# A change to a kernel

A Trainium2 kernel in raw Bass. Each change is traced through the code before it is run; then its result is given, and at the end why.

## The inputs

From the reference program:

~~~python
D_MODEL = 1024
BATCH = 1
SEQ = 256
DEPTH = 2
CHUNK = 64
HEAD_DIM = 64
D_POOL = D_MODEL // 4
POOL_WINDOWS = (2, 4, 8, 16)
N_POOL_GROUPS = len(POOL_WINDOWS)
POOL_GROUP = D_POOL // N_POOL_GROUPS
D_CHUNK = 3 * D_MODEL // 8
N_CHUNK_HEADS = D_CHUNK // HEAD_DIM
LEFT_CHUNKS = 8
BAND = (LEFT_CHUNKS + 1) * CHUNK
REL_CLIP = 128
D_SB = D_MODEL - D_POOL - D_CHUNK
N_SB_HEADS = D_SB // HEAD_DIM
SB_BLOCK = 128
D_IN = D_POOL + 3 * D_CHUNK + 3 * D_SB
D_FF = ((8 * D_MODEL // 3 + 127) // 128) * 128
N_EXPERTS = 8
TOP_K = 2
D_FF_EXPERT = D_FF
N_DENSE = (DEPTH + 1) // 2
N_MOE = DEPTH // 2
ALPHA = (2.0 * DEPTH) ** 0.25
BETA = (8.0 * DEPTH) ** -0.25
LN_EPS = 1e-5
RMS_EPS = 1e-6
NEG_INF = -1e30
GRID_W = 64
BLOCK = 128
NA_HEADS = 8
NA_ROW_K = 8
NA_COL_K = 16
SW_Q_HEADS = 8
SW_KV_HEADS = 2
SW_WINDOW = 128
DIFF_HEADS = 4
N_BRANCH = 3
BRANCH_W = 512
D_FF_2 = 2816
ROPE_THETA = 10000.0
EPS = 1e-6
NEG = -1e30
A_W = NA_HEADS * HEAD_DIM
B_QW = SW_Q_HEADS * HEAD_DIM
def setup_inputs(seed=0):
    out = dict(first_inputs(seed))
    for name, value in second_inputs(seed + 1).items():
        if name != "x":
            out[name + "_2"] = value
    return out
def setup_inputs(seed=0):
    import zlib
    import numpy as np
    out = dict(_drawn_inputs(seed))
    spreads = {}
    factors = {'pool_scale': 3.155, 'sw_sink_2': 8.0, 'diff_lambda_k1_2': 4.998, 'ffn2_post_g_2': 2.706}
    for name, (base, spread) in spreads.items():
        noise = np.random.default_rng([zlib.crc32(name.encode()), seed]).standard_normal(out[name].shape)
        drawn = base * np.exp(spread * noise) if base else spread * noise
        out[name] = __import__('jax').numpy.asarray(drawn.astype(out[name].dtype))
    for name, factor in factors.items():
        out[name] = (out[name] * factor).astype(out[name].dtype)
    return out
~~~

## The kernel

This version passes the check below. Parts that the changes do not touch are left out, as marked.

~~~python
import math
from contextlib import ExitStack
import numpy as np
import concourse.bass as bass
from concourse import mybir
F32 = mybir.dt.float32
F32R = mybir.dt.float32r
I32 = mybir.dt.int32
U32 = mybir.dt.uint32
BF16 = mybir.dt.bfloat16
ALU = mybir.AluOpType
ACT = mybir.ActivationFunctionType
AX_X = mybir.AxisListType.X
P = 128
D = 1024
S = 256
TT = S // P
KD = D // P
HD = 64
N_LAYERS = 2
FF = 2816
FCH = 256
N_FCH = FF // FCH
N_EXPERTS = 8
# ... lines 25 to 32 left out
D_IN = 2560
# ... lines 34 to 43 left out
MIX = (("in", "qk0", 512, 0), ("in", "va", 512, 1024), ("in", "qk1", 512, 512), ("in", "kb", 256, 1536),
# ... lines 45 to 50 left out
UNITS = {"na": (1, 1, 1, ((2, 1), (2, 0), (2, 1), (2, 0), (2, 1), (2, 0), (2, 0), (2, 0))),
# ... lines 52 to 60 left out
CAUSAL = ("chunk", "sb")
# ... lines 62 to 65 left out
HALVES = {"chunk": (5, 1, 1, ((2, 1), (2, 0), (1, 1), (1, 0), (1, 0), (0, 0))),
          "sb": (0, 1, 2, ((1, 0), (0, 0), (0, 0), (0, 0), (0, 0), (0, 0)))}
SPLIT_AT = {"chunk": {0: 1, 3: 0, 4: 1, 5: 0}, "sb": {}}
HI_PARTS = {0: (0, 1), 3: (0,), 4: (1,), 5: (0,)}
LO_PARTS = {0: (0, 1), 4: (0,), 5: (1,)}
HI_PARTS_BEHIND = (1,)
# ... lines 72 to 77 stand in the diff
    chunk_mask = np.where(k // 64 <= q // 64, 0.0, NEG)[:, ::-1]
    sb_mask = np.where(k < q, 0.0, NEG)
    sw_mask = np.where(np.abs(q - k) <= 128, 0.0, NEG)
    c0 = np.clip(q % GRID_W - 8, 0, GRID_W - 16)
# ... lines 82 to 102 left out
class Chunk:
    def __init__(self, half, rest):
        self.half, self.rest = half, rest
    def at(self, base):
        return self.half * 2 + (self.rest + base)
    def turns(self, first):
        return self.half + (self.rest // 2 + first)
    def next(self, n=1):
        return Chunk(self.half, self.rest + n)
# ... lines 112 to 117 left out
def program(nc, a, out):
    with ExitStack() as ctx:
        def sb(name, shape, dt=F32):
            return ctx.enter_context(nc.sbuf_tensor(name, shape, dt))
        def sem(name):
            return ctx.enter_context(nc.semaphore(name))
        with nc.sbuf_tensor("x_hi", [P, TT, D], F32R) as x_hi, \
                nc.sbuf_tensor("kept", [P, 2 * FCH], F32) as _, \
                nc.sbuf_tensor("x_lo", [P, TT, D], F32R) as x_lo, \
                nc.sbuf_tensor("y_hi", [P, D], F32R) as y_hi, \
                nc.sbuf_tensor("y_lo", [P, D], F32R) as y_lo:
# ... lines 129 to 134 stand in the diff
        hi_a = sb("hi_a", [P, 2, 4096], F32R)
        lo_a = sb("lo_a", [P, 2, 4096], F32R)
        with nc.sbuf_tensor("mixb", [P, TT, 3072], F32) as mixb:
            pass
        with nc.sbuf_tensor("lo_b", [P, 2, 2048], F32R) as lo_b:
            pass
        raw_b = sb("raw_b", [P, 2, 2048])
        hi_b = sb("hi_b", [P, 2048], F32R)
        x = sb("x", [P, TT, D])
        uT_hi = sb("uT_hi", [P, KD, S], F32R)
        uT_lo = sb("uT_lo", [P, KD, S], F32R)
# ... lines 146 to 149 left out
        qkT = sb("qkT", [P, 2, 512])
        with nc.sbuf_tensor("lo_c", [P, 2048], F32R) as lo_c:
            pass
        sc = sb("sc", [P, 2, TT, S])
        pT = sb("pT", [P, 2, TT, S])
        bias = sb("bias", [P, 2, TT, S])
        mask = sb("mask", [P, TT, S])
        ident = sb("ident", [P, P])
        rope = sb("rope", [P, 2, TT, HD])
        pre_g = sb("pre_g", [P, 3 * N_LAYERS * KD])
        stat = sb("stat", [P, 256])
# ... lines 161 to 168 left out
        ss = stat[:, 0:8]
        rstd = stat[:, 8:16]
        sm = stat[:, 16:18]
        smb = stat[:, 204:206]
        ssb = stat[:, 200:202]
# ... lines 174 to 179 stand in the diff
        esink = stat[:, 48:56].rearrange("p (s t) -> p s t", t=TT)
        rsum = stat[:, 56:64].rearrange("p (s t) -> p s t", t=TT)
        logit = stat[:, 64:80].rearrange("p (t e) -> p t e", t=TT)
        top = stat[:, 80:82]
        rank = stat[:, 208:224].rearrange("p (t e) -> p t e", t=TT)
# ... lines 185 to 201 left out
        hi_c = x_hi[:, :, :].rearrange("p t d -> p (t d)")
        def centred(tt):
            return rows[:, 0, 512 + D * tt:512 + D * (tt + 1)]
        sums = rows[0:64, :, 0:512]
        def places(which):
            return tp[:, which // 2, 8 * which:8 * which + 8]
        def hot():
            return tp[:, 1, 0:S]
        def hot_opening():
            return acc[:, 2, 0:S]
        def pick(odd):
# ... lines 213 to 218 stand in the diff
        ext1 = a["rel_rows"]
        na_bias = nc.dram_tensor("na_bias", [NA_HEADS, S, S], F32, kind="Internal").ap()
        ext2 = a["rpb_rows"]
        x_rows = nc.dram_tensor("x_rows", [S, D], F32, kind="Internal").ap()
# ... lines 223 to 234 left out
        s_al = [sem("s_al0"), sem("s_al1")]
        s_bl = [sem("s_bl0"), sem("s_bl1")]
        s_ahi = sem("s_ahi")
        s_ahalf = sem("s_ahalf")
        s_alo = sem("s_alo")
# ... lines 240 to 243 left out
        s_bused = sem("s_bused")
        s_pp = sem("s_pp")
        s_ppa = sem("s_ppa")
        s_ppv = sem("s_ppv")
# ... lines 248 to 252 left out
        s_tlo = sem("s_tlo")
# ... lines 254 to 319 left out
        s_fill = sem("s_fill")
        s_fea = sem("s_fea")
        s_fev = sem("s_fev")
        s_rope = sem("s_rope")
# ... lines 324 to 329 stand in the diff
        def gain_rows():
            seq = []
            for i in range(N_LAYERS):
                seq += [a["pool_scale"][i], a["g_mix"][i], a["ln1_g"][i], a["ln1_b"][i], a["ln2_g"][i], a["ln2_b"][i]]
# ... lines 334 to 339 left out
        block = ctx.enter_context(nc.Block())
        def causal(tile, slot):
            return tile[:, slot, :, :].rearrange("p t k -> p (t k)")[:, 0:CAUSAL_W]
        def causal_part(tile, slot, tt):
# ... lines 344 to 360 stand in the diff
                for r in range(4):
                    both(a_side, b_side, Chunk(half, rest + r), e, r + 1, e, r)
                pairs = (N_FCH - 5) // 2 if following else (N_FCH - 5) // 2 - 1
                with eng.Fori(0, pairs) as i:
                    for r in range(2):
                        both(a_side, b_side, Chunk(i + half, rest + 4 + r), e, i * 2 + (r + 5), e, i * 2 + (r + 4))
                if not following:
                    for j in range(N_FCH - 3, N_FCH - 1):
                        both(a_side, b_side, Chunk(half, rest + j), e, j + 1, e, j)
                if following:
                    both(a_side, b_side, Chunk(half, rest + N_FCH - 1), following, 0, e, N_FCH - 1)
# ... lines 372 to 385 left out
        def units_in(kind, it):
            before, between, behind, items = UNITS[kind]
            return before + between + behind if it is None else sum(items[it])
        def halves_in(kind, it):
            before, between, behind, items = HALVES[kind]
# ... lines 391 to 397 left out
        def both(a_side, b_side, c, ea, ja, eb, jb):
            a_side(c.next(), ea, ja)
            b_side(c, eb, jb)
        evicted_at = {}
        @block.sync
        def _(sp):
# ... lines 404 to 424 left out
            def gate_up(weights, slot, e, j, gs=(0, 1)):
                for g in gs:
                    sp.dma_start(raw_a[:, slot, g * 2048:(g + 1) * 2048],
                                 weights[0][bass.ds(e * P, P), bass.ds(j * 4096 + g * 2048, 2048)]) \
                      .then_inc(s_al[slot], 16)
            def first(weights, j):
                sp.wait_ge(s_alo, n["a"] - 1)
                gate_up(weights, n["a"] % 2, 0, j)
                n["a"] += 1
            def ffn(weights, experts, earlier, ahead=None):
# ... lines 435 to 437 left out
                def side_a(c, e, j):
                    sp.wait_ge(s_alo, c.at(a0 + 1))
                    gate_up(weights, (a0 + c.rest) % 2, e, j)
                def side_b(c, e, j):
                    slot = (b0 + c.rest) % 2
                    if experts > 1:
                        sp.wait_ge(s_blo, c.at(b0))
                    else:
                        sp.wait_ge(s_bused, c.at(bu0 - 1))
                    sp.dma_start(raw_b[:, slot, :], weights[1][bass.ds(e * P, P), bass.ds(j * 2048, 2048)]) \
                      .then_inc(s_bl[slot], 16)
                def both(c, e, j, ea, ja):
                    if experts == 1:
                        side_a(c, ea, ja)
                        side_b(c, e, j)
                        return
                    sp.wait_ge(s_alofront, c.at(1))
                    gate_up(weights, (a0 + c.rest) % 2, ea, ja, (0,))
                    side_b(c, e, j)
                    sp.wait_ge(s_alo, c.at(a0 + 1))
                    gate_up(weights, (a0 + c.rest) % 2, ea, ja, (1,))
                def expert(e, half, odd, last):
# ... lines 460 to 464 left out
                    both(c, e, N_FCH - 3, e, N_FCH - 1)
                    if last:
                        n["a"] = a0 + experts * N_FCH
                    for r in range(2):
                        c = Chunk(half + 4, odd + 1 + r)
# ... lines 470 to 483 stand in the diff
                        expert(ep * 2 + 1, ep * N_FCH + 5, 1, False)
                    expert(experts - 2, (experts // 2 - 1) * N_FCH, 0, False)
                    expert(experts - 1, (experts // 2 - 1) * N_FCH + 5, 1, True)
# ... lines 487 to 519 left out
        def _(pe):
# ... lines 521 to 523 left out
            def split3(out_ap, l_hi, l_lo, r_hi, r_lo, start, stop):
                nc.tensor.matmul(out_ap, l_hi, r_hi, start=start, stop=False, skip_group_check=True)
                nc.tensor.matmul(out_ap, l_hi, r_lo, start=False, stop=False, skip_group_check=True)
                return nc.tensor.matmul(out_ap, l_lo, r_hi, start=False, stop=stop, skip_group_check=True)
# ... lines 528 to 550 left out
                    turn_tile(0, src, n["rows"] + 1, n["g"], n["lo"])
# ... lines 552 to 608 left out
                turn_tile(0, x, n["rows"] + 1, g, lo)
# ... lines 610 to 665 left out
            def ffn(experts, sparse=False, ahead=False):
# ... lines 667 to 689 left out
                def gate_up_turning(c, e, j):
# ... lines 691 to 693 left out
                    pe.wait_ge(s_ahi, c.at(a0 + 1))
                    pe.wait_ge(s_ppv, c.half * 4 + (2 * c.rest - 2 + ppv0))
# ... lines 696 to 704 left out
                    pe.wait_ge(s_alo, c.at(a0 + 1))
# ... lines 706 to 708 left out
                    mm.then_inc(s_pp, TT)
                def gate_up(c, e, j):
# ... lines 711 to 717 left out
                    pe.wait_ge(s_alo, c.at(a0 + 1))
# ... lines 719 to 721 left out
                    else:
                        pe.wait_ge(s_ppv, c.half * 4 + (2 * c.rest - opening + ppv0))
                    if sparse and isinstance(j, int) and j == 0:
                        pe.wait_ge(s_glo, e.index + 1)
                    wh = hi_a[:, slot, :].rearrange("p (g k n) -> p g k n", g=2, k=KD)
                    wl = lo_a[:, slot, :].rearrange("p (g k n) -> p g k n", g=2, k=KD)
                    for tt in range(tiles):
                        if opening and tt == 1:
                            turn(Chunk(c.half, c.rest - 1))
                        wait_tile(tt)
                        tile = e.odd if sparse else tt
# ... lines 733 to 747 stand in the diff
                    pe.wait_ge(s_tlo, c.at(lo0 + 1))
                def part(c, kk, tt, e, j, halves=(0, 1)):
                    slot = (b0 - 1 + c.rest) % 2
                    first = isinstance(j, int) and j == 0 and kk == 0 and (sparse or is_first(e))
                    last = isinstance(j, int) and j == N_FCH - 1 and kk == 1 and (sparse or experts == 1 or is_last(e))
                    bank = 2 * e.odd if sparse else 2 * tt
                    hb = hi_c if slot and not sparse or is_last_rows(e, j) and sparse else hi_b
                    k, ts = (slot, slice(kk * P, (kk + 1) * P)) if sparse else (2 * slot + kk,
# ... lines 756 to 762 left out
                def down_by_kind(c, e, j):
                    slot, bank = (b0 - 1 + c.rest) % 2, 2 * e.odd
                    first = isinstance(j, int) and j == 0
                    last = isinstance(j, int) and j == N_FCH - 1
                    pe.wait_ge(s_bhi, c.at(b0))
                    pe.wait_ge(s_thi, c.at(lo0 + 1))
# ... lines 769 to 773 left out
                    pe.wait_ge(s_blo, c.at(b0 + 1))
# ... lines 775 to 779 left out
                    pe.wait_ge(s_tlo, c.at(lo0 + 1))
# ... lines 781 to 786 left out
                def down(c, e, j):
                    if sparse:
                        return down_by_kind(c, e, j)
                    enter(c)
                    for kk in range(2):
# ... lines 792 to 797 stand in the diff
                        turn(Chunk(0, 0))
                def side_b(c, e, j):
                    if not sparse and isinstance(j, int) and j == 0 and is_first(e):
                        pe.wait_ge(s_accfree, n["acc"])
                    if experts == 1 and isinstance(j, int) and j == N_FCH - 2:
# ... lines 803 to 808 left out
                    if sparse and is_last(e) and isinstance(j, int) and j == N_FCH - 2:
# ... lines 810 to 812 left out
                        part(c, 1, 0, e, j).then_inc(s_bused, 1)
                        return
                    down(c, e, j).then_inc(s_bused, 1)
# ... lines 816 to 830 left out
                def tail(c, e, j):
# ... lines 832 to 847 left out
                    for tt in range(TT):
                        if experts == 1 and tt == 1:
                            part(Chunk(c.half, c.rest - 1), 1, 1, e, j - 1).then_inc(s_bused, 1)
                        for h in range(2):
                            part(c, 0, tt, e, j, (h,))
                            if ahead and tt == 1 and h == 1:
# ... lines 854 to 860 stand in the diff
                n["g"] += k
                n["lo"] += k
                n["pp"] += 2 * k
# ... lines 864 to 869 left out
            def attend(kind, src, between, behind, item):
# ... lines 871 to 886 left out
                def qk(m):
                    M = m0 + m
# ... lines 889 to 1025 left out
                def turn(src, c0, tt):
                    n["lo"] += 1
                    group([(kk * P, src[:, tt, c0 + kk * P:c0 + (kk + 1) * P]) for kk in range(4)],
                          (s_tlo, n["lo"]), 0)
                    n["g"] += 1
                    turned[tt] = n["lo"]
# ... lines 1032 to 1348 left out
        def _(act):
# ... lines 1350 to 1411 left out
            def split_y(odd):
                nc.scalar.activation(y_hi[:, :].rearrange("p (h c) -> p h c", h=2), acc[:, 2 * odd:2 * odd + 2, :],
                                     ACT.Copy).then_inc(s_yhi, 1)
# ... lines 1415 to 1417 left out
            def ffn(experts, final=False, sparse=False, scaled=False):
# ... lines 1419 to 1422 left out
                def hi_next(c, part):
                    if final and isinstance(c.half, int) and c.at(0) >= last - 1:
                        return
                    slot = (a1 + c.rest) % 2
                    if part == 0:
                        act.wait_ge(s_al[slot], c.turns(0) * 32 + (base[slot] + 32))
                    cs = slice(part * 2048, (part + 1) * 2048)
                    nc.scalar.activation(hi_a[:, slot, cs], raw_a[:, slot, cs], ACT.Copy) \
                      .then_inc((s_ahalf, s_ahi)[part], 1)
                def silu(c, which=range(tiles)):
                    for tt in which:
                        bank = c.rest % 2 if sparse else tt
                        act.wait_ge(s_pp, c.half * 4 + (2 * c.rest + tt + 1 + TT - tiles + pp0))
                        nc.scalar.activation(rows[:, tt, 0:FCH], pp[:, bank, 0:FCH], ACT.Silu,
                                             scale=pre_rstd[:, tt:tt + 1] if scaled else 1.0) \
                          .then_inc(s_ppa, TT // tiles)
                def hi_hidden(c):
                    slot = (b0 - 1 + c.rest) % 2
                    act.wait_ge(s_tps, c.at(g0 + 1))
                    ks = slice(slot, slot + 1) if sparse else slice(2 * slot, 2 * slot + 2)
                    nc.scalar.activation(hT_hi[:, ks, :].rearrange("p k s -> p (k s)"),
                                         tp[:, 0 if sparse else (g0 + c.rest) % 2, 0:tiles * S], ACT.Copy).then_inc(s_thi, 1)
                def hi_rows(c, dst):
                    slot = (b0 - 1 + c.rest) % 2
                    act.wait_ge(s_bl[slot], c.turns(0) * 16 + (base_b[slot] + 16))
                    nc.scalar.activation(dst[:, :], raw_b[:, slot, :], ACT.Copy).then_inc(s_bhi, 1)
                def last_rows(c):
                    act.wait_ge(s_bused, c.at(bu0 - 1))
                    hi_rows(c, hi_c if (b0 - 1 + c.rest) % 2 else hi_b)
                def down_side(c):
                    slot = (b0 - 1 + c.rest) % 2
                    if not sparse:
                        hi_hidden(c)
                    act.wait_ge(s_bused, c.at(bu0 if sparse else bu0 - 1))
# ... lines 1457 to 1462 stand in the diff
                    if scaled:
                        n["pre"] += 1
# ... lines 1465 to 1470 stand in the diff
                        hi_next(c, 0)
                        nc.scalar.activation(stat[:, 146:147], zcol, ACT.Square)
                        return
                    if sparse and is_last(e) and isinstance(j, int) and j == N_FCH - 2:
# ... lines 1475 to 1491 left out
                    if sparse and isinstance(j, int) and j == 0:
                        act.wait_ge(s_bused, c.at(bu0))
# ... lines 1494 to 1496 left out
                def tail(c, e, j):
                    if sparse:
                        for h in range(2):
# ... lines 1500 to 1506 stand in the diff
                    landed_b[(b0 - 1 + c) % 2] += 16
                n["bu"] += k - 1
                n["a"] += k
# ... lines 1510 to 1528 left out
            def soft_exp(m, kind):
                M = n["m0"] + m
# ... lines 1531 to 1534 left out
                for tt in range(TT):
                    dst = causal_part(sc, M % 2, tt) if kind in CAUSAL else sc[:, M % 2, tt, :]
# ... lines 1537 to 1545 left out
            def sb_sigmoids(m):
                M = n["m0"] + m
# ... lines 1548 to 1685 left out
                def turned(tt, k0, src):
                    n["g"] += 1
                    act.wait_ge(s_tps, n["g"])
                    nc.scalar.activation(uT_hi[:, k0:k0 + 4, tt * P:(tt + 1) * P],
                                         src.rearrange("p (k s) -> p k s", k=4), ACT.Copy).then_inc(s_thi, 1)
# ... lines 1691 to 1849 left out
        def _(dve):
            n = Tally()
            def link(ins):
                n["dve"] += 1
                ins.then_inc(s_dve, 1)
                dve.wait_ge(s_dve, n["dve"])
            def signal(s):
                dve.sem_inc(s, 1)
# ... lines 1858 to 1955 left out
            def ffn(experts, final=False, sparse=False, scaled=False):
# ... lines 1957 to 1963 left out
                def lo_next(c, part):
# ... lines 1965 to 1967 left out
                    dve.wait_ge((s_ahalf, s_ahi)[part], c.at((half0, a1)[part] + 1))
# ... lines 1969 to 1971 left out
                    if part:
                        ins.then_inc(s_alo, 1)
                    elif experts > 1:
                        ins.then_inc(s_alofront, 1)
                def hidden(c, e, which=range(tiles)):
                    for tt in which:
                        dve.wait_ge(s_ppa, c.half * 4 + (2 * c.rest + tt + 1 + TT - tiles + ppa0))
                        bank = c.rest % 2 if sparse else tt
                        o, s, u = rows[:, tt, FCH:2 * FCH], rows[:, tt, 0:FCH], pp[:, bank, FCH:2 * FCH]
                        if scaled:
                            ins = nc.vector.scalar_tensor_tensor(out=o, in0=s, scalar=pre_rstd[:, tt:tt + 1], in1=u,
                                                                 op0=ALU.mult, op1=ALU.mult)
                        elif experts == 1 or sparse:
                            ins = nc.vector.tensor_tensor(o, s, u, ALU.mult)
                        else:
                            ins = nc.vector.scalar_tensor_tensor(out=o, in0=s,
                                                                 scalar=gates[:, tt, bass.ds(e.index, 1)],
                                                                 in1=u, op0=ALU.mult, op1=ALU.mult)
                        ins.then_inc(s_ppv, TT // tiles)
                def turned(c):
                    slot = (b0 + c.rest) % 2
                    dve.wait_ge(s_thi, c.at(hi0 + 1))
                    ks = slice(slot, slot + 1) if sparse else slice(2 * slot, 2 * slot + 2)
                    nc.vector.tensor_tensor(hT_lo[:, ks, :].rearrange("p k s -> p (k s)"),
                                            tp[:, 0 if sparse else (g0 + c.rest) % 2, 0:tiles * S],
                                            hT_hi[:, ks, :].rearrange("p k s -> p (k s)").bitcast(F32),
                                            ALU.subtract).then_inc(s_tlo, 1)
                def lo_b_rows(c, spare=False, own=False):
                    dve.wait_ge(s_bhi, c.at(b0 + 1))
                    slot = (b0 + c.rest) % 2
                    hb = hi_c if slot and not sparse or spare else hi_b
                    lb = lo_b[:, slot, :] if experts == 1 or own else lo_c[:, :]
                    if experts > 1 and not (sparse or own):
# ... lines 2005 to 2010 stand in the diff
                    body(Chunk(0, 0), Expert(0, 0), None)
                def merge_before(tt, e):
# ... lines 2013 to 2018 stand in the diff
                        turned(c)
                        lo_next(Chunk(c.half, c.rest - 1), 1)
                        return
                    if experts == 1 and isinstance(j, int) and j == N_FCH - 1:
# ... lines 2023 to 2054 left out
                              .then_inc(s_merged, 1)
                def tail(c, e, j):
                    if sparse:
                        for h in range(2):
# ... lines 2059 to 2065 stand in the diff
                n["b"] += k
                n["bu"] += k - 1
                n["g"] += k
                n["thi"] += k
# ... lines 2070 to 2072 left out
            def norm_sum(tt, sparse=False, factor=ALPHA):
                bank = 2 - 2 * tt if sparse else 2 * tt
                for h in range(2):
# ... lines 2076 to 2078 left out
                    if sparse:
                        ins = nc.vector.scalar_tensor_tensor(out=o, in0=y, scalar=gates[:, tt, N_EXPERTS - 1:N_EXPERTS],
                                                             in1=o, op0=ALU.mult, op1=ALU.add, accum_out=total)
                    else:
                        ins = nc.vector.scalar_tensor_tensor(out=o, in0=o, scalar=factor, in1=y, op0=ALU.mult,
                                                             op1=ALU.add, accum_out=total)
                link(ins)
                nc.vector.tensor_scalar(nmean[:, tt:tt + 1], sm[:, tt:tt + 1], smb[:, tt:tt + 1], -1.0 / D * D ** -0.5,
                                        ALU.add, ALU.mult).then_inc(s_nmean, 1)
# ... lines 2088 to 2156 left out
            def attend(kind, dst, ahead, item, done=None, opening=None, early=None, scored=None):
# ... lines 2158 to 2162 left out
                def scores(m):
                    M = m0 + m
# ... lines 2165 to 2203 left out
                def stick(m):
                    M = m0 + m
# ... lines 2206 to 2216 left out
                def combine(it):
                    M = m0 + 2 * it
# ... lines 2219 to 2233 left out
                def output(it):
                    I, M = i0 + it, m0 + it
# ... lines 2236 to 2312 left out
                def turned(tt, k0, src):
                    n["thi"] += 1
                    n["g"] += 1
                    dve.wait_ge(s_thi, n["thi"])
                    ks, ts = slice(k0, k0 + 4), slice(tt * P, (tt + 1) * P)
                    nc.vector.tensor_tensor(uT_lo[:, ks, ts], src.rearrange("p (k s) -> p k s", k=4),
                                            uT_hi[:, ks, ts].bitcast(F32), ALU.subtract).then_inc(s_tlo, 1)
# ... lines 2320 to 2377 left out
                def ahead():
                    lo_halves()
                    halves(halves_in("chunk", None) - 4)
# ... lines 2381 to 2493 left out
                def turn(which):
                    dve.wait_ge(s_fea, evicted[which][0])
                    dve.wait_ge(s_fev, evicted[which][1])
                    rotate(projected(which)[1], 2 if which == "kb" else 8, which == "qb")
                def mix(kind, dst, first=None, turned=None, done=None):
                    def ahead():
                        if first:
                            first()
                        units(UNITS[kind][2])
# ... lines 2503 to 2709 left out
            def link(ins):
                n["pool"] += 1
                ins.then_inc(s_pool, 1)
                g.wait_ge(s_pool, n["pool"])
# ... lines 2714 to 2959 left out
~~~

## The check

Each version is built for the chip and then run in the instruction-level simulator with its race detector on. The run must end, and the outputs must be finite and agree with the reference within bounds. A version can fail by a data race, a semaphore race, a deadlock, NaN or inf, wrong values, a read of memory that it has not written, or a refusal by the build. The simulator fills memory that was never written with NaN and refuses most reads of bytes that still belong to an earlier tile. The race detector takes semaphore waits and drains, with what follows from them, as order. Queue order serves between TensorE's matmuls and transposes, except in the row-tile case below; on another engine it does not order a compute instruction's write after an earlier compute instruction's read, whatever the distance. It also counts as data races, when nothing orders them, two engines on one PSUM bank and 32-partition quadrant, reads included; two matmuls from different row tiles of one tiling mode into one bank and quadrant; and two Pool instructions in which different Q7 cores both read or both write the same 16 partitions, the cores being counted from each operand's start partition. A wait on an engine's compute instruction covers its earlier compute instructions. Most reads of SBUF or PSUM bytes last written under another tensor's name are refused, padding included.

## Change 1, to the kernel above

~~~diff
--- before.py
+++ after.py
@@ -72,6 +72,7 @@
 OUT_HALVES = {1: (0, 2), 2: (2, 4), 3: (0, 2), 4: (2, 4)}
 OUT_ADDED = (3, 5)
 OUT_AT = {"na": 0, "sw": 0, "diff": 1280}
+PAIRED = (3, 7)
 def shape_constants():
     q = np.arange(S)[:, None]
     k = np.arange(S)[None, :]
@@ -129,6 +130,8 @@
             pass
         with nc.sbuf_tensor("before_picked", [P, 2 * D + 2 * FCH], F32) as _, nc.sbuf_tensor("picked", [P, D], F32) as picked:
             pass
+        with nc.sbuf_tensor("before_mixed", [P, TT, D], F32) as _, nc.sbuf_tensor("mixed_rows", [P, TT, D_IN], F32R) as mixed_rows:
+            pass
         t = sb("t", [P, TT, D])
         rows = sb("rows", [P, TT, D_IN])
         raw_a = sb("raw_a", [P, 2, 4096])
@@ -174,6 +177,7 @@
         nmean = stat[:, 148:152]
         pre_rstd = stat[:, 152:154]
         pre_q = stat[:, 154:156]
+        pre_minus = stat[:, 156:158]
         half_pow = stat[:, 20:28]
         negmax = stat[:, 32:40].rearrange("p (s t) -> p s t", t=TT)
         psums = stat[:, 40:48].rearrange("p (s t) -> p s t", t=TT)
@@ -213,6 +217,14 @@
             return (hT_hi, hT_lo)[odd][:, 2, :]
         def put(odd):
             return (hT_hi, hT_lo)[odd][:, 3, :]
+        def mixed(part, which):
+            return mixed_rows[:, part, 512 * (which + 1):512 * (which + 2)]
+        def block_of(tile, slot, deep):
+            return tile[:, slot, :].rearrange("p (g c) -> p g c", g=2)[:, :, 1024 * deep:1024 * (deep + 1)]
+        kept_1 = pT[:, 1, :, :].rearrange("p t k -> p (t k)")
+        kept_5 = sc[:, 0, :, :].rearrange("p t k -> p (t k)")
+        kept_6 = sc[:, 1, :, :].rearrange("p t k -> p (t k)")
+        kept_7 = qkT[:, 0, :]
         acc = ctx.enter_context(nc.psum_tensor("acc", [P, 4, 512], F32))
         pp = ctx.enter_context(nc.psum_tensor("pp", [P, TT, 512], F32))
         tp = ctx.enter_context(nc.psum_tensor("tp", [P, 2, 512], F32))
@@ -324,6 +336,15 @@
         s_roped = sem("s_roped")
         s_sig = sem("s_sig")
         s_mixed = sem("s_mixed")
+        s_sides = sem("s_sides")
+        s_sidehi = sem("s_sidehi")
+        s_sidelo = sem("s_sidelo")
+        s_sum_in = sem("s_sum_in")
+        s_blockhi = sem("s_blockhi")
+        s_blocklo = sem("s_blocklo")
+        s_product = sem("s_product")
+        s_kept = sem("s_kept")
+        s_joined = sem("s_joined")
         s_out = sem("s_out")
         def row_bcast(ap1d):
             return ap1d.unsqueeze(0).to_broadcast([P, ap1d.shape[0]])
@@ -344,17 +365,15 @@
             return causal(tile, slot)[:, 0:P] if tt == 0 else causal(tile, slot)[:, P:CAUSAL_W]
         def wide(w, cols, n=512):
             return w[:, KD * cols:KD * (cols + n)]
-        def ffn_walk(eng, experts, a_side, b_side, head, tail):
+        def ffn_walk(eng, experts, a_side, b_side, head, tail, paired):
             head()
             if experts == 1:
                 e = Expert(0, 0)
-                for r in range(2):
-                    both(a_side, b_side, Chunk(0, r), e, r + 1, e, r)
-                with eng.Fori(0, (N_FCH - 5) // 2) as i:
-                    for r in range(2):
-                        both(a_side, b_side, Chunk(i, 2 + r), e, i * 2 + (r + 3), e, i * 2 + (r + 2))
-                for j in range(N_FCH - 3, N_FCH - 1):
-                    both(a_side, b_side, Chunk(0, j), e, j + 1, e, j)
+                for j in range(N_FCH - 1):
+                    if j + 1 in PAIRED:
+                        paired(Chunk(0, j + 1), e, j + 1)
+                    elif j not in PAIRED:
+                        both(a_side, b_side, Chunk(0, j), e, j + 1, e, j)
                 tail(Chunk(0, N_FCH - 1), e, N_FCH - 1)
                 return
             def expert(e, half, rest, following):
@@ -470,14 +489,22 @@
                         if not last:
                             both(c, e, N_FCH - 2 + r, e + 1, r)
                         else:
-                            if experts > 1:
-                                side_b(c, e, N_FCH - 2 + r)
+                            side_b(c, e, N_FCH - 2 + r)
                             if ahead:
                                 ahead(r)
-                            if experts == 1:
-                                side_b(c, e, N_FCH - 2 + r)
                 if experts == 1:
-                    expert(0, 0, 0, True)
+                    for j in range(N_FCH - 2):
+                        c = Chunk(0, j)
+                        if j in PAIRED:
+                            side_b(c, 0, j)
+                            side_a(c, 0, j + 2)
+                        else:
+                            both(c, 0, j, 0, j + 2)
+                    n["a"] = a0 + N_FCH
+                    for j in range(N_FCH - 2, N_FCH):
+                        if ahead:
+                            ahead(j - N_FCH + 2)
+                        side_b(Chunk(0, j), 0, j)
                 else:
                     with sp.Fori(0, experts // 2 - 1) as ep:
                         expert(ep * 2, ep * N_FCH, 0, False)
@@ -733,15 +760,15 @@
                         mm = products(pp[:, tt, :], range(KD), slice(tile * P, (tile + 1) * P),
                                       lambda k: wh[:, :, k, :], lambda k: wl[:, :, k, :])
                         mm.then_inc(s_pp, TT // tiles)
-                def turn(c):
+                def turn(c, behind=False):
                     bank = 0 if sparse else (g0 + c.rest) % 2
                     pe.wait_ge(s_ppv, c.half * 4 + (2 * c.rest + 2 + ppv0))
                     pe.wait_ge(s_tlo, c.at(lo0 if sparse else lo0 - 1))
                     for kk in range(2):
                         for tt in range(tiles):
                             at = (kk * tiles + tt) * P
-                            mm = nc.tensor.transpose(tp[:, bank, at:at + P],
-                                                     rows[:, tt, FCH + kk * P:FCH + (kk + 1) * P], ident[:, :])
+                            src = pT[:, 0, tt, :] if behind else rows[:, tt, FCH:2 * FCH]
+                            mm = nc.tensor.transpose(tp[:, bank, at:at + P], src[:, kk * P:(kk + 1) * P], ident[:, :])
                     mm.then_inc(s_tps, 1)
                 def enter(c):
                     pe.wait_ge(s_blo, c.at(b0 + 1))
@@ -792,6 +819,56 @@
                         for tt in range(tiles):
                             mm = part(c, kk, tt, e, j)
                     return mm
+                def product(bank, high, low, slot, deep, start=False):
+                    wh = hi_a[:, slot, :].rearrange("p (g k n) -> p g k n", g=2, k=KD)
+                    wl = lo_a[:, slot, :].rearrange("p (g k n) -> p g k n", g=2, k=KD)
+                    for kk in range(4):
+                        k = 4 * deep + kk
+                        mm = split3(bank, high(kk), low(kk), wh[:, :, k, :], wl[:, :, k, :], start and kk == 0, kk == 3)
+                    mm.then_inc(s_product, 1)
+                def of_tile(tt, deep):
+                    ts = slice(tt * P, (tt + 1) * P)
+                    return lambda kk: uT_hi[:, 4 * deep + kk, ts], lambda kk: uT_lo[:, 4 * deep + kk, ts]
+                def of_sides(which):
+                    return (lambda kk: mixed(0, which)[:, kk * P:(kk + 1) * P],
+                            lambda kk: mixed(1, which)[:, kk * P:(kk + 1) * P])
+                def paired(c, e, j):
+                    own, other = (a0 + j) % 2, (a0 + j + 1) % 2
+                    done, kept = n["blocklo"], n["kept"]
+                    first, second, third = pp[:, 1, :], pp[:, 0, :], tp[:, (g0 + j + 1) % 2, :]
+                    pe.wait_ge(s_ppv, 2 * j + ppv0)
+                    pe.wait_ge(s_blocklo, done + 1)
+                    product(first, *of_tile(0, 0), own, 0, True)
+                    pe.wait_ge(s_blocklo, done + 2)
+                    pe.wait_ge(s_sidelo, n["ffn"] + 1)
+                    product(second, *of_sides(0), own, 1, True)
+                    pe.wait_ge(s_blocklo, done + 3)
+                    pe.wait_ge(s_kept, kept + 1)
+                    product(first, *of_sides(1), other, 0)
+                    pe.wait_ge(s_blocklo, done + 5)
+                    pe.wait_ge(s_kept, kept + 2)
+                    product(second, *of_sides(3), own, 0)
+                    pe.wait_ge(s_kept, kept + 3)
+                    product(first, *of_sides(2), other, 1)
+                    pe.wait_ge(s_blocklo, done + 6)
+                    pe.wait_ge(s_tlo, lo0 + j)
+                    product(third, *of_tile(0, 1), own, 1, True)
+                    pe.wait_ge(s_blocklo, done + 7)
+                    pe.wait_ge(s_kept, kept + 4)
+                    product(first, *of_tile(1, 1), other, 0)
+                    pe.sem_inc(s_pp, 4)
+                    n["blocklo"] += 7
+                    n["kept"] += 4
+                    before = Chunk(0, j - 1)
+                    enter(before)
+                    for kk in range(2):
+                        for tt in range(TT):
+                            mm = part(before, kk, tt, e, j - 1)
+                        if kk == 0:
+                            turn(c)
+                    mm.then_inc(s_bused, 1)
+                    turn(c.next(), True)
+                    down(c, e, j).then_inc(s_bused, 1)
                 def head():
                     gate_up(Chunk(0, 0), Expert(0, 0), 0)
                     if experts > 1 and not sparse:
@@ -854,7 +931,8 @@
                                 bank_free[0] = bank_free[1] = (s_tlo, lo0 + experts * N_FCH)
                                 turn_ahead(g0 + experts * N_FCH, lo0 + experts * N_FCH)
                             part(c, 1, tt, e, j, (h,)).then_inc((s_accfront, s_acc)[h][tt], 1)
-                ffn_walk(pe, experts, gate_up, side_b, head, tail)
+                ffn_walk(pe, experts, gate_up, side_b, head, tail, paired)
+                n["ffn"] += experts == 1
                 k = experts * N_FCH
                 n["a"] += k
                 n["b"] += k
@@ -1457,6 +1535,72 @@
                     hi_rows(c, hi_c if slot and not sparse else hi_b)
                     if sparse:
                         hi_hidden(c)
+                def block_high(slot, deep, raw_slot, raw_deep):
+                    nc.scalar.activation(block_of(hi_a, slot, deep), block_of(raw_a, raw_slot, raw_deep), ACT.Copy) \
+                      .then_inc(s_blockhi, 1)
+                def sum_high(slot, deep, raw_slot, raw_deep, count):
+                    act.wait_ge(s_sum_in, n["sums"] + count)
+                    block_high(slot, deep, raw_slot, raw_deep)
+                def sides_high():
+                    act.wait_ge(s_sides, n["ffn"] + 1)
+                    for which in range(4):
+                        nc.scalar.activation(mixed(0, which), (qkT[:, 0, :], kept_6, kept_5, qkT[:, 1, :])[which],
+                                             ACT.Copy).then_inc(s_sidehi, 1)
+                def keep(dst, bank, count):
+                    act.wait_ge(s_product, n["product"] + count)
+                    nc.scalar.activation(dst, pp[:, bank, :], ACT.Copy).then_inc(s_kept, 1)
+                def joined_silu(src, tt, count, minus):
+                    act.wait_ge(s_joined, n["joined"] + count)
+                    scale = ((pre_minus if minus else pre_rstd)[:, tt:tt + 1] if scaled else -1.0 if minus else 1.0)
+                    nc.scalar.activation(src[:, 0:FCH], src[:, 0:FCH], ACT.Silu, scale=scale).then_inc(s_ppa, 1)
+                def before_pair(c, j):
+                    own, other = (a1 + j) % 2, (a1 + j + 1) % 2
+                    silu(c)
+                    act.wait_ge(s_al[own], base[own] + 32 * ((j - 2) // 2 + 1))
+                    act.wait_ge(s_al[other], base[other] + 32 * ((j - 1) // 2 + 1))
+                    block_high(own, 0, other, 0)
+                    if j == PAIRED[0]:
+                        sides_high()
+                    down_side(c)
+                    sum_high(own, 1, other, 0, 1)
+                def beside_pair(c, j):
+                    own, other = (a1 + j) % 2, (a1 + j + 1) % 2
+                    silu(c)
+                    sum_high(other, 0, other, 0, 3)
+                    sum_high(other, 1, own, 0, 2)
+                    down_side(c)
+                def paired(c, e, j):
+                    own, other = (a1 + j) % 2, (a1 + j + 1) % 2
+                    behind = c.next()
+                    beside_pair(Chunk(0, j - 1), j)
+                    keep(kept_1, 1, 1)
+                    block_high(own, 0, own, 1)
+                    keep(kept_5, 0, 2)
+                    block_high(own, 1, other, 1)
+                    keep(kept_6, 1, 3)
+                    sum_high(other, 0, other, 1, 4)
+                    joined_silu(kept_6, 0, 1, True)
+                    keep(kept_7, 1, 5)
+                    joined_silu(kept_7, 1, 2, True)
+                    joined_silu(kept_1, 0, 3, False)
+                    act.wait_ge(s_bused, c.at(bu0 - 1))
+                    hi_rows(c, hi_c if (b0 - 1 + j) % 2 else hi_b)
+                    act.wait_ge(s_product, n["product"] + 7)
+                    nc.scalar.activation(rows[:, 1, 0:FCH], pp[:, 1, 0:FCH], ACT.Silu,
+                                         scale=pre_rstd[:, 1:2] if scaled else 1.0).then_inc(s_ppa, 1)
+                    n["sums"] += 4
+                    n["product"] += 7
+                    n["joined"] += 3
+                    act.sem_inc(s_ahalf, 2)
+                    act.sem_inc(s_ahi, 2)
+                    hi_hidden(c)
+                    hi_next(c, 0)
+                    hi_hidden(behind)
+                    act.wait_ge(s_bused, behind.at(bu0 - 1))
+                    hi_rows(behind, hi_c if (b0 - 1 + j + 1) % 2 else hi_b)
+                    hi_next(c, 1)
+                    for p in range(2):
+                        hi_next(behind, p)
                 def head():
                     if sparse:
                         nc.scalar.activation(stat[:, 146:147], zcol, ACT.Silu)
@@ -1465,6 +1609,11 @@
                         act.wait_ge(s_pre, n["pre"])
                     body(Chunk(0, 0), Expert(0, 0), None)
                 def body(c, e, j):
+                    if experts == 1 and isinstance(j, int) and j + 2 in PAIRED:
+                        before_pair(c, j + 2)
+                        return
+                    if experts == 1 and isinstance(j, int) and j + 1 in PAIRED:
+                        return
                     if sparse and is_last_rows(e, j):
                         silu(c)
                         hi_hidden(c)
@@ -1500,7 +1649,8 @@
                             act.wait_ge(s_ylast, h + 1)
                             split_y_half(e.odd, h)
                         hi_next(c, 1)
-                ffn_walk(act, experts, body, lambda c, e, j: None, head, tail)
+                ffn_walk(act, experts, body, lambda c, e, j: None, head, tail, paired)
+                n["ffn"] += experts == 1
                 k = experts * N_FCH
                 for c in range(k):
                     landed[(a1 + c) % 2] += 32
@@ -2005,6 +2155,109 @@
                         dve.wait_ge(s_bused, c.at(bu0))
                     nc.vector.tensor_tensor(lb, raw_b[:, slot, :], hb[:, :].bitcast(F32),
                                             ALU.subtract).then_inc(s_blo, 1)
+                def block_low(slot, deep, raw_slot, raw_deep, dead=False):
+                    n["block"] += 1
+                    dve.wait_ge(s_blockhi, n["block"])
+                    nc.vector.tensor_tensor(block_of(lo_a, slot, deep), block_of(raw_a, raw_slot, raw_deep),
+                                            block_of(hi_a, slot, deep).bitcast(F32), ALU.subtract) \
+                      .then_inc(s_blocklo, 1)
+                    if dead:
+                        dve.wait_ge(s_blocklo, n["block"])
+                        signal(s_alo)
+                def sum_in(slot, deep, other_slot, other_deep):
+                    nc.vector.tensor_tensor(block_of(raw_a, slot, deep), block_of(raw_a, slot, deep),
+                                            block_of(raw_a, other_slot, other_deep), ALU.add).then_inc(s_sum_in, 1)
+                def sides():
+                    def whole(dst, tt, deep):
+                        ks, ts = slice(4 * deep, 4 * deep + 4), slice(tt * P, (tt + 1) * P)
+                        link(nc.vector.tensor_tensor(dst.rearrange("p (k s) -> p k s", k=4),
+                                                     uT_hi[:, ks, ts].bitcast(F32), uT_lo[:, ks, ts].bitcast(F32),
+                                                     ALU.add))
+                    if scaled:
+                        link(nc.vector.tensor_scalar(pre_minus, pre_rstd, -1.0, None, ALU.mult))
+                    whole(kept_5, 1, 0)
+                    whole(kept_6, 1, 1)
+                    link(nc.vector.tensor_tensor(qkT[:, 0, :], kept_6, kept_5, ALU.subtract))
+                    whole(kept_6, 0, 0)
+                    link(nc.vector.tensor_tensor(kept_5, kept_6, kept_5, ALU.subtract))
+                    link(nc.vector.scalar_tensor_tensor(out=kept_6, in0=qkT[:, 0, :], scalar=-1.0, in1=kept_6,
+                                                        op0=ALU.mult, op1=ALU.subtract))
+                    whole(qkT[:, 1, :], 0, 1)
+                    link(nc.vector.scalar_tensor_tensor(out=qkT[:, 1, :], in0=kept_6, scalar=-1.0, in1=qkT[:, 1, :],
+                                                        op0=ALU.mult, op1=ALU.subtract))
+                    signal(s_sides)
+                def sides_low():
+                    for which in range(4):
+                        n["side"] += 1
+                        dve.wait_ge(s_sidehi, n["side"])
+                        ins = nc.vector.tensor_tensor(mixed(1, which),
+                                                      (qkT[:, 0, :], kept_6, kept_5, qkT[:, 1, :])[which],
+                                                      mixed(0, which).bitcast(F32), ALU.subtract)
+                    ins.then_inc(s_sidelo, 1)
+                def before_pair(c, j):
+                    own, other = (a1 + j) % 2, (a1 + j + 1) % 2
+                    hidden(c, None)
+                    if j == PAIRED[0]:
+                        sides()
+                    block_low(own, 0, other, 0)
+                    sum_in(other, 0, own, 0)
+                    if j == PAIRED[0]:
+                        sides_low()
+                    sum_in(own, 0, own, 1)
+                    turned(c)
+                    lo_b_rows(c)
+                    block_low(own, 1, other, 0)
+                    sum_in(other, 0, own, 1)
+                def joined_hidden(src, tt, dst, count, minus):
+                    dve.wait_ge(s_ppa, ppa0 + count)
+                    o, s, u = dst, src[:, 0:FCH], src[:, FCH:2 * FCH]
+                    if scaled or minus:
+                        scalar = (pre_minus if minus else pre_rstd)[:, tt:tt + 1] if scaled else -1.0
+                        ins = nc.vector.scalar_tensor_tensor(out=o, in0=s, scalar=scalar, in1=u, op0=ALU.mult,
+                                                             op1=ALU.mult)
+                    else:
+                        ins = nc.vector.tensor_tensor(o, s, u, ALU.mult)
+                    ins.then_inc(s_ppv, 1)
+                def paired(c, e, j):
+                    own, other = (a1 + j) % 2, (a1 + j + 1) % 2
+                    before, behind = Chunk(0, j - 1), c.next()
+                    hidden(before, e)
+                    block_low(other, 0, other, 0)
+                    block_low(other, 1, own, 0)
+                    turned(before)
+                    lo_b_rows(before)
+                    block_low(own, 0, own, 1, True)
+                    block_low(own, 1, other, 1)
+                    sum_in(other, 1, other, 0)
+                    dve.wait_ge(s_product, n["product"] + 4)
+                    dve.wait_ge(s_kept, n["kept"] + 3)
+                    nc.vector.tensor_tensor(kept_6, pp[:, 0, :], kept_6, ALU.add).then_inc(s_joined, 1)
+                    joined_hidden(kept_6, 0, rows[:, 0, FCH:2 * FCH], 2 * j + 1, True)
+                    block_low(other, 0, other, 1, True)
+                    dve.wait_ge(s_kept, n["kept"] + 4)
+                    nc.vector.tensor_tensor(kept_7, kept_7, kept_5, ALU.add).then_inc(s_joined, 1)
+                    joined_hidden(kept_7, 1, rows[:, 1, FCH:2 * FCH], 2 * j + 2, True)
+                    dve.wait_ge(s_product, n["product"] + 6)
+                    nc.vector.tensor_tensor(kept_1, tp[:, (g0 + j + 1) % 2, :], kept_1, ALU.add).then_inc(s_joined, 1)
+                    joined_hidden(kept_1, 0, pT[:, 0, 0, :], 2 * j + 3, False)
+                    lo_b_rows(c)
+                    dve.wait_ge(s_ppa, ppa0 + 2 * j + 4)
+                    o, s, u = pT[:, 0, 1, :], rows[:, 1, 0:FCH], pp[:, 1, FCH:2 * FCH]
+                    if scaled:
+                        ins = nc.vector.scalar_tensor_tensor(out=o, in0=s, scalar=pre_rstd[:, 1:2], in1=u,
+                                                             op0=ALU.mult, op1=ALU.mult)
+                    else:
+                        ins = nc.vector.tensor_tensor(o, s, u, ALU.mult)
+                    ins.then_inc(s_ppv, 1)
+                    n["product"] += 7
+                    n["kept"] += 4
+                    turned(c)
+                    lo_next(c, 0)
+                    turned(behind)
+                    lo_b_rows(behind)
+                    lo_next(c, 1)
+                    for p in range(2):
+                        lo_next(behind, p)
                 def head():
                     if scaled:
                         wait_pre()
@@ -2013,6 +2266,11 @@
                     dve.wait_ge(s_scat, e.index * 2 + (tt - 1))
                     merge(tt, 2 * (1 - e.odd), e.index - 1)
                 def body(c, e, j):
+                    if experts == 1 and isinstance(j, int) and j + 2 in PAIRED:
+                        before_pair(c, j + 2)
+                        return
+                    if experts == 1 and isinstance(j, int) and j + 1 in PAIRED:
+                        return
                     if sparse and is_last_rows(e, j):
                         lo_b_rows(c, True, True)
                         hidden(c, e)
@@ -2059,7 +2317,7 @@
                             split_y_half(e.odd, experts + h, h)
                         dve.wait_ge(s_merged, 2 * experts)
                         left.extend([(c, 0), (c, 1)])
-                ffn_walk(dve, experts, body, lambda c, e, j: None, head, tail)
+                ffn_walk(dve, experts, body, lambda c, e, j: None, head, tail, paired)
                 k = experts * N_FCH
                 n["a"] += k
                 n["half"] += k
~~~

### Trace

1. The diff, in order.
 - Constant `PAIRED = (3, 7)`; alias `mixed_rows` (F32R) intended to lie over `rows`; `pre_minus` at stat 156:158.
 - Views: `mixed` (rows columns 512 to 2560), `block_of` (half the k range of one weight slot, both g), `kept_1/5/6/7` in pT, sc and qkT.
 - Nine semaphores: s_sides, s_sidehi, s_sidelo, s_sum_in, s_blockhi, s_blocklo, s_product, s_kept, s_joined.
 - `ffn_walk` for one expert is unrolled and pairs chunks (3,4) and (7,8). SP's load loop is unrolled too.
 - PE: `turn(behind)`, `product`, `paired` on pp banks 0 and 1 and one tp bank.
 - ACT: `block_high`, `sum_high`, `sides_high`, `keep`, `joined_silu`, `before_pair`, `paired`.
 - DVE: `block_low`, `sum_in`, `sides`, `sides_low`, `before_pair`, `joined_hidden`, `paired`.

2. The walk. For j=0, 1 `both` runs a_side(1), b_side(0), a_side(2), b_side(1). At j=2 `paired(Chunk(0, 3), e, 3)` runs; j=3 is skipped by `elif j not in PAIRED`; j=4 gives a_side(5), b_side(4). PE's `paired` itself does b side 2 (`part(before, ...)`) and 3 (`down(c, e, j)`). Chunks 7 and 8 repeat this, and j=9 gives a_side(10), b_side(9). Each chunk appears once. On ACT and DVE, `body` for 1 becomes `before_pair(c, 3)`, and `body` for 2 returns because `paired` does its work.

3. Loads on SP. Does chunk 5 overwrite raw_a too early? At j=3, `side_a` waits `s_alo >= a0+4` and refills slot (a0+3)%2, which is own. Chunks 0 to 2 give a0+3; the fourth is the `signal(s_alo)` after `block_low(own, 0, own, 1, True)`. What follows in DVE's `paired` before `lo_next` reads raw_a only in the other slot: `block_low(own, 1, other, 1)`, `sum_in(other, 1, other, 0)`, `block_low(other, 0, other, 1, True)`. The wait on s_blocklo before the sem_inc makes the earlier reads complete. ACT's reads of own are behind s_blockhi. The other slot is freed by the second signal, a0+5, which is the count that j=4 asks for. Closed.

4. Landing counts on ACT. `hi_next(Chunk 0)` waits base+32 in slot a1%2. The pair at j=3 waits base[own]+32 and base[other]+64. These agree with `hi_next(c)` serving chunk c+2: chunk 3 would be c=1, turn 0, and chunk 4 would be c=2, turn 1. The line that sets a1 is left out, but the pair's closing `hi_next(c, 0)` with c=3 for chunk 5 fits. `act.sem_inc(s_ahalf, 2)` and `(s_ahi, 2)` stand in for chunks 3 and 4.

5. The algebra at j=3. Write B11, B21 for own deep 0 and 1, and B12, B22 for other. Raw sums: #1 other0 = B12+B11; #2 own0 = B11+B21; #3 other0 = B11+B12+B21; #4 other1 = the sum of all four. hi/lo blocks are own0=B12, own1=sum #1, other0=sum #3, other1=sum #2, own0=B21, own1=B22, other0=sum #4. PE consumes own 0, own 1, other 0, own 0, other 1, own 1, other 0. Its waits are done+1, +2, +3, +5, +6, +7; the fifth product needs block 4 and stands behind the done+5 wait. The order matches.

6. hi/lo blocks rewritten while PE reads? `block_high(own, 0, own, 1)` comes after `keep(kept_1, 1, 1)`, which waits product 1, the reader of own 0. `block_high(own, 1, other, 1)` follows product 2. `sum_high(other, 0, ..., 4)` follows product 3. Each lo write waits s_blockhi after that. Closed.

7. PSUM banks. ACT reads pp bank 1 after product 1, and PE adds product 3 only after `s_kept` kept+1. DVE's `kept_6` join reads bank 0 after s_product+4 and kept+3; no later product of the pair writes bank 0. ACT's final silu reads bank 1 and increments s_ppa; DVE's read of the second half waits `ppa0 + 2 * j + 4`. Closed.

8. New names. `mixed(0, which)` is written by ACT and `mixed(1, which)` by DVE, both as mixed_rows, before PE's `s_sidelo` wait. The four sides come from `sides()`, where every write is linked, and ACT waits s_sides. The third dimension of `rows` has the same extent as the alias, with a filler of the size of `t` ahead of it. Operands of DVE and ACT are SBUF, or one PSUM input. Legal.

9. DVE's read-after-write on raw_a. Sum #1 writes other0 and `block_low(own, 1, other, 0)` reads it. The latter waits s_blockhi from ACT's `sum_high(..., 1)`, which itself waited s_sum_in+1. Ordered. Sums #2, #3 and #4 close through counts 2, 3 and 4 likewise.

10. DVE's write-after-read on raw_a. In `before_pair`:
 `block_low(own, 0, other, 0)` has `block_of(raw_a, raw_slot, raw_deep)` as an input, so it reads raw_a other0.
 `sum_in(other, 0, own, 0)` then writes `block_of(raw_a, slot, deep)`, the same 2 x 1024 columns of other0.
 Is there a wait between them? `block_low` waits s_blockhi before its instruction, increments s_blocklo after it, and waits s_blocklo only `if dead:`; here dead is False. `sum_in` holds no wait. So on DVE the two are adjacent, with queue order alone. The check states that queue order off TensorE does not order a write after an earlier read.

11. Might an indirect path order them? The s_blocklo increment is waited on by PE, and DVE does not wait for anything of PE's between the two lines. ACT's s_blockhi covers ACT's read of other0, not DVE's. The Trainium skill's Vector engine page describes a DRAIN between DVE ops, yet says that it is a start-to-start gap and no visibility fence. In any case the automatic flush is not an explicit drain in the program. Nothing orders the pair.

12. The same shape recurs. `block_low(own, 1, other, 0)` reads other0 and `sum_in(other, 0, own, 1)` writes it next. Sum #1 reads own0, and sum #2, `sum_in(own, 0, own, 1)`, writes own0. For j=3 `sides_low` lies between, but its s_sidehi waits concern ACT copies that need only s_sides, signalled before sum #1. For j=7 even those are absent. In `paired`, `block_low(own, 1, other, 1)` reads other1 and `sum_in(other, 1, other, 0)` writes it. By contrast `sides()` puts `link` after each step, and the dead blocks wait.

13. Deadlock, briefly. PE's first product needs block 1, from `before_pair`, which asks only for silu of chunk 1 and the two loads. Chunk 4's load needs s_alo a0+3, from chunk 2's split during body 0. `down_side(1)` needs the turn of chunk 1, whose line in PE's `side_b` is left out. No cycle appears in the printed lines.

14. Weighing. Counts, algebra, banks and refills hold as printed. The fault is the unguarded in-place sums over raw_a on DVE. The first is met at the first dense FFN's pair (3,4), where other0 is overwritten after an unfenced read. It stands on every schedule, since no semaphore path exists. The values might still come out right, but the race detector should refuse the run. The forecast is a data race in SBUF.

Verdict before the run: it fails with a data race (chance of passing: 20 in 100).

### Result

The version passed the check. It also gave the right result on a Trainium2 chip.

## Why change 1 passed

A near version failed with a data race:

~~~text
RaceCondition: Single-core race (core 0)
WRITE(raw_a) without proper synchronization with prior op READ(raw_a) which is Activation instruction #109, but this WRITE is only synchronized with Activation instructions through #106.
Prior Instruction I-14897 : ACT Activation wait:S[s_al1]>=176 out=[dt.float32r@hi_a_set+4096:[[8192, 128], [1, 2048]]] in=[dt.float32@raw_a_set+4096:[[8192, 128], [1, 2048]], 0, 1, 0] func=ActivationFunctionType.Copy  update:S[s_ahalf]++1
[cut]
~~~

From that version to this one:

~~~diff
--- before.py
+++ after.py
@@ -1613,4 +1613,6 @@
                         before_pair(c, j + 2)
                         return
+                    if experts == 1 and isinstance(j, int) and j + 1 in PAIRED:
+                        return
                     if sparse and is_last_rows(e, j):
                         silu(c)
@@ -2267,4 +2269,6 @@
                     if experts == 1 and isinstance(j, int) and j + 2 in PAIRED:
                         before_pair(c, j + 2)
+                        return
+                    if experts == 1 and isinstance(j, int) and j + 1 in PAIRED:
                         return
                     if sparse and is_last_rows(e, j):
~~~

The weakest place is `raw_a`, which the pair turns into scratch: DVE's `sum_in` overwrites raw weights that ACT also reads. The order across engines comes from counts. `block_low` waits `s_blockhi` before each sum that overwrites a block ACT has copied, and the `dead` form waits `s_blocklo` before it frees a slot.

Those counts hold only if no ordinary split of the same slots also runs. `ffn_walk` still calls `body` for j=2 and j=6. The guard `j + 1 in PAIRED: return` on ACT and DVE keeps these calls from running the ordinary body beside `paired`.

The near version lacked both guards. Its earlier access was an ACT Copy of `raw_a` into `hi_a`, 2048 columns at 4096, updating `s_ahalf`: the form of `hi_next(c, 0)`. The later WRITE was ordered with ACT only through #106, not #109. The writer is not named; it is likely DVE's `sum_in`.

The feared DVE read and then `sum_in` on the same bytes drew no report, and the chip result was right. A likely reason, which no message confirms, is that each `sum_in` itself reads the block it writes. The check's stated rule alone would not excuse the pair. The deciding rule, order across engines by counted waits, comes from the check and the code.

The trace in hindsight. Steps 10 and 12 read the lines rightly and found no wait between the accesses; what went wrong is the forecast that step 14 built on step 11's "Nothing orders the pair". Step 10 set `block_low(own, 0, other, 0)` against `sum_in(other, 0, own, 0)` and step 14 expected the detector to refuse the run for it. The run refused nothing, so step 14's "on every schedule" was too strong.

Not weighed: `sum_in` has `block_of(raw_a, slot, deep)` as both output and first input, so its own read of those bytes lies between the earlier read and the write. That this is what satisfied the detector is likely, not shown. For the chip, the Trainium skill calls the VectorE queue strict FIFO and describes the flush after each op; its staleness warning concerns a read after a write, which step 11 stretched to a write after a read.

Step 2 saw that `body` for 2 returns, but no step asked what would happen without that return, though it carries the raw_a ordering. The printed helper `hi_next`, which reads `raw_a` with no `s_sum_in` wait, pointed to it, though the ordinary body's calls are left out. The sums, load and landing counts of steps 3 to 5 recount correctly.

To carry over. When a special path takes over chunks from a generic walk and reuses their raw buffer as scratch, check on every engine that the generic body is skipped for those chunks, and that counted waits order each overwrite after the other engines' reads. Before calling a same-engine overwrite a certain race, note whether the writer also reads those bytes.
